# A change to a kernel

A Trainium2 kernel in Tile. Each change is traced through the code before it is run; then its result is given, and at the end why.

## The inputs

From the reference program:

~~~python
D_MODEL = 1024
BATCH = 1
SEQ = 256
DEPTH = 1
HEAD_DIM = 64
BLOCK = 128
DIL_PATTERNS = ((128, 1), (512, 4), (2048, 16))
N_DIL_GROUPS = 3
DIL_HEADS_PER_GROUP = 8
DIL_HEADS = N_DIL_GROUPS * DIL_HEADS_PER_GROUP
DIL_WIDTH = DIL_HEADS * HEAD_DIM
DIL_MERGED = DIL_HEADS_PER_GROUP * HEAD_DIM
SWA_WINDOW = 128
SWA_Q_HEADS = 16
SWA_KV_HEADS = 2
SWA_Q_WIDTH = SWA_Q_HEADS * HEAD_DIM
SWA_KV_WIDTH = SWA_KV_HEADS * HEAD_DIM
IN_WIDTHS = (DIL_WIDTH, DIL_WIDTH, DIL_WIDTH, SWA_Q_WIDTH, SWA_KV_WIDTH, SWA_KV_WIDTH, D_MODEL, D_MODEL)
IN_WIDTH = sum(IN_WIDTHS)
MOE_GROUPS = 4
EXPERTS_PER_GROUP = 8
N_EXPERTS = MOE_GROUPS * EXPERTS_PER_GROUP
TOP_K = 2
D_EXPERT = 512
RMS_EPS = 1e-6
kernel_name = 'hybrid_dilated_swa_sink_hiermoe_block'
_drawn_inputs = setup_inputs
def setup_inputs(seed: int = 0) -> dict:
    key = jax.random.key(seed)
    ks = jax.random.split(key, 20)
    f32 = jnp.float32
    def nrm(k, shape, fan_in):
        return jax.random.normal(k, shape, f32) * (fan_in ** -0.5)
    return {
        'x': jax.random.normal(ks[0], (BATCH, SEQ, D_MODEL), f32),
        'g_mix': 1.0 + 0.05 * jax.random.normal(ks[1], (DEPTH, D_MODEL), f32),
        'w_in': nrm(ks[2], (DEPTH, D_MODEL, IN_WIDTH), D_MODEL),
        'sinks': jax.random.normal(ks[3], (DEPTH, SWA_Q_HEADS), f32),
        'w_br_dil': nrm(ks[4], (DEPTH, DIL_MERGED, D_MODEL), DIL_MERGED),
        'w_br_swa': nrm(ks[5], (DEPTH, SWA_Q_WIDTH, D_MODEL), SWA_Q_WIDTH),
        'w_out': nrm(ks[6], (DEPTH, D_MODEL, D_MODEL), D_MODEL),
        'g_ffn': 1.0 + 0.05 * jax.random.normal(ks[7], (DEPTH, D_MODEL), f32),
        'w_group': nrm(ks[8], (DEPTH, D_MODEL, MOE_GROUPS), D_MODEL),
        'b_group': 0.01 * jax.random.normal(ks[9], (DEPTH, MOE_GROUPS), f32),
        'w_router': nrm(ks[10], (DEPTH, D_MODEL, N_EXPERTS), D_MODEL),
        'b_router': 0.01 * jax.random.normal(ks[11], (DEPTH, N_EXPERTS), f32),
        'w_e_gate': nrm(ks[12], (DEPTH, N_EXPERTS, D_MODEL, D_EXPERT), D_MODEL),
        'w_e_up': nrm(ks[13], (DEPTH, N_EXPERTS, D_MODEL, D_EXPERT), D_MODEL),
        'w_e_down': nrm(ks[14], (DEPTH, N_EXPERTS, D_EXPERT, D_MODEL), D_EXPERT),
        'g_final': 1.0 + 0.05 * jax.random.normal(ks[15], (D_MODEL,), f32),
    }
def setup_inputs(seed=0):
    import zlib
    import numpy as np
    out = dict(_drawn_inputs(seed))
    spreads = {}
    factors = {'b_group': 6.28, 'b_router': 3.94}
    for name, (base, spread) in spreads.items():
        noise = np.random.default_rng([zlib.crc32(name.encode()), seed]).standard_normal(out[name].shape)
        drawn = base * np.exp(spread * noise) if base else spread * noise
        out[name] = __import__('jax').numpy.asarray(drawn.astype(out[name].dtype))
    for name, factor in factors.items():
        out[name] = (out[name] * factor).astype(out[name].dtype)
    return out
~~~

## The kernel

This version passes the check below. Parts that the changes do not touch are left out, as marked.

~~~python
from contextlib import ExitStack
import numpy as np
import concourse.bass as bass
import concourse.tile as tile
from concourse import mybir
from concourse._compat import with_exitstack
F32 = mybir.dt.float32
F32R = mybir.dt.float32r
I32 = mybir.dt.int32
U32 = mybir.dt.uint32
AF = mybir.ActivationFunctionType
ALU = mybir.AluOpType
AX = mybir.AxisListType
P = 128
T = 256
D = 1024
NT = T // P
NK = D // P
EPS = 1e-6
# ... lines 20 to 30 stand in the diff
    d0 = p - c[:, :P]
    d1 = p + P - c
    def dist(delta, unit, back, ratio):
        ok = (delta >= 0) & (delta % unit == 0) & (delta <= back * unit)
        return np.where(ok, delta * ratio, BIG)
    ratio = [2.0 ** (-8.0 * g / 3.0) for g in range(3)]
    cols = [dist(d0, u, b, r) for u, b, r in zip(DIL_UNITS, DIL_BACK, ratio)]
    cols += [dist(d1, u, b, r) for u, b, r in zip(DIL_UNITS, DIL_BACK, ratio)]
    cols += [dist(d0, 1, 127, 1.0), dist(d1, 1, 127, 1.0)]
    big = np.concatenate(cols, axis=1)
# ... lines 41 to 47 stand in the diff
    qd = np.stack([-0.125 / _sig_dil(2 * a + half) for a in range(4)], axis=1)
    qs = np.stack([-0.125 / _sig_swa(2 * a + half) for a in range(8)], axis=1)
    small = np.concatenate([ident, tri, ones, count, eidx, gwt, qd, qs], axis=1)
    return small.astype(np.float32), big.astype(np.float32)
# ... lines 52 to 55 left out
C_ID, C_TRI, C_ONE, C_CNT, C_EIX, C_GWT, C_QD, C_QS = 0, 128, 256, 384, 512, 544, 548, 552
C_SMALL = 560
B_DIL0, B_DIL1, B_SWA0, B_SWA1 = 0, 384, 1152, 1280
C_BIG = 1536
@with_exitstack
def tile_hybrid_block(
    ctx: ExitStack,
    tc: tile.TileContext,
    x, g_mix, w_in, sinks, w_br_dil, w_br_swa, w_out, g_ffn, w_group, b_group,
    w_router, b_router, w_e_gate, w_e_up, w_e_down, g_final, c_small, c_big, out,
):
    nc = tc.nc
    x, w_in, out = x[0], w_in[0], out[0]
    w_br_dil, w_br_swa, w_out = w_br_dil[0], w_br_swa[0], w_out[0]
    w_group, w_router = w_group[0], w_router[0]
# ... lines 71 to 88 stand in the diff
    warm = sb.tile([P, 2], F32, tag="warm", name="warm")
    nc.gpsimd.memset(warm[:, 0:1], 1.0)
    nc.gpsimd.memset(warm[:, 1:2], EPS)
    eps = warm[:, 1:2]
    wout = sb.tile([P, 1], F32, tag="wout", name="wout")
# ... lines 94 to 100 stand in the diff
            src, k0, nk, c0, ncol = self.items[self.n]
            s = self.free.pop(0)
# ... lines 103 to 109 stand in the diff
            self.tiles[self.n] = (t, s)
            self.n += 1
    units = []
    items = []
    def unit(src, nk, c0, ncol, kind, arg=None):
        first = len(items)
        for k0 in range(0, nk, 4):
            items.append((src, k0, min(4, nk - k0), c0, ncol))
        units.append(dict(first=first, nk=nk, ncol=ncol, kind=kind, arg=arg))
    for g in range(3):
        unit(w_in, 8, O_QD + 512 * g, 512, "qd", g)
        unit(w_in, 8, O_KD + 512 * g, 512, "kd", g)
        unit(w_in, 8, O_VD + 512 * g, 512, "vd", g)
    unit(w_in, 8, O_KS, 256, "kvs")
    for j in range(2):
        unit(w_in, 8, O_QS + 512 * j, 512, "qs", j)
    for j in range(2):
        unit(w_in, 8, O_GD + 512 * j, 512, "gd", j)
    for j in range(2):
        unit(w_in, 8, O_GS + 512 * j, 512, "gs", j)
    for j in range(2):
        unit(w_br_dil, 4, 512 * j, 512, "brd", j)
    for j in range(2):
        unit(w_br_swa, 8, 512 * j, 512, "brs", j)
    for j in range(2):
# ... lines 135 to 158 stand in the diff
        u, kp = conv_next
        if u >= len(units):
            return
        un = units[u]
        n, half = un["first"] + kp // 2, kp % 2
        while stream.n <= n:
            stream.load()
# ... lines 166 to 172 stand in the diff
        V.tensor_tensor(out=w[:, 1, :, :ncol], in0=r, in1=w[:, 0, :, :ncol].bitcast(F32), op=ALU.subtract)
        wtiles[(u, kp)] = w
        last = kp == un["nk"] // 2 - 1
        if half == 1 or last:
            stream.free.append(s)
            stream.load()
        conv_next[:] = [u + 1, 0] if last else [u, kp + 1]
    convert.count = 0
    small = {}
    def sm(name, shape, dt=F32):
        return sb.tile(shape, dt, tag=name, name=name)
    gps = bank("T", [P, 512], "gps")
    PE.transpose(gps[:, 0:8], grow, ident[0:8, 0:8])
    for r in range(2):
        PE.transpose(gps[:, 8 + 4 * r:12 + 4 * r], frow[:, r::2], ident[0:4, 0:4])
# ... lines 188 to 192 left out
        A.activation(dst, ssq, AF.Sqrt, scale=1.0 / D, bias=eps)
# ... lines 194 to 200 left out
    V.tensor_tensor_reduce(out=ht[:, 1, :], in0=xt[:, 1, :], in1=xt[:, 1, :], scale=1.0, scalar=0.0,
                           op0=ALU.mult, op1=ALU.add, accum_out=ssq[:, 1:2])
    for t in range(NT):
        rstd_of(rs0[:, t:t + 1], ssq[:, t:t + 1])
    V.tensor_scalar(ht[:, 0, :], xt[:, 0, :], rs0[:, 0:1], None, op0=ALU.mult)
    A.activation(ht[:, 1, :], xt[:, 1, :], AF.Copy, scale=rs0[:, 1:2])
    for kq in range(4):
        pt = bank(("T", "V")[kq % 2], [P, 2, T], f"hps{kq}")
        for t in range(NT):
            for kk in range(2):
                k = 2 * kq + kk
                PE.transpose(pt[:, kk, t * P:(t + 1) * P], ht[:, t, k * P:(k + 1) * P], ident)
        for kk in range(2):
            k = 2 * kq + kk
            A.activation(hT_hi[:, k, :], pt[:, kk, :], AF.Copy, scale=gcol[:, k:k + 1])
# ... lines 216 to 231 stand in the diff
        bankn[0] ^= 1
        return bank(f"A{bankn[0]}", [P, 512], f"acc{acc.n}")
    acc.n = 0
    def three(o, a_hi, a_lo, b_hi, b_lo, start, stop):
        mm(o, a_hi, b_hi, start, False)
        mm(o, a_lo, b_hi, False, False)
        mm(o, a_hi, b_lo, False, stop)
    flip = [0]
    def copy_any(dst, src):
        flip[0] ^= 1
        if flip[0]:
            V.tensor_copy(dst, src)
        else:
            A.copy(dst, src)
    def evac(un, half, o):
        kind, arg = un["kind"], un["arg"]
# ... lines 248 to 262 stand in the diff
                V.tensor_copy(vs[t], tp[:, t * P:(t + 1) * P])
        elif kind in ("qs", "qd"):
            for cc in range(2):
                c = 2 * half + cc
                if kind == "qs":
                    dst, col = qs[:, 4 * arg + c, :], cs[:, C_QS + 4 * arg + c:C_QS + 4 * arg + c + 1]
                else:
                    dst, col = qk[arg][:, 0, c, :], cs[:, C_QD + c:C_QD + c + 1]
                V.tensor_scalar(dst, ov[:, cc, :], col, None, op0=ALU.mult)
        elif kind == "kd":
            A.copy(qk[arg][:, 1, 2 * half:2 * half + 2, :], ov)
        elif kind == "vd":
# ... lines 275 to 287 stand in the diff
            x2 = late["x2"]
            V.tensor_tensor(
                out=x2[:, half, 2 * arg:2 * arg + 2, :, :].rearrange("p k r c -> p k c r"),
                in0=o.rearrange("p (k c r) -> p k c r", k=2, r=2),
                in1=late["x"][:, half, 512 * arg:512 * arg + 512].rearrange("p (k c r) -> p k c r", k=2, r=2),
                op=ALU.add)
    def unit_steps(u):
        un = units[u]
        nkp = un["nk"] // 2
        kind = un["kind"]
        npass = 1 if kind == "kvs" else 2
        for half in range(npass):
            acc.n += 1
            o = acc()
            for kp in range(nkp):
# ... lines 303 to 336 left out
    def softmax(pt_, parts, sinkcols=None):
# ... lines 338 to 343 left out
        for i, (s, dist, scale, init) in enumerate(parts):
# ... lines 345 to 347 left out
            V.tensor_tensor_reduce(out=v, in0=s, in1=dist, scale=float(scale), scalar=init,
                                   op0=ALU.add, op1=ALU.min, accum_out=nm[:, i:i + 1])
            A.activation(v, v, AF.Exp, bias=nm[:, i:i + 1], scale=-1.0, accum_out=den[:, i:i + 1])
            views.append(v)
        if sinkcols is not None:
            es = sb.tile([P, 4], F32, tag="es", name=f"es{softmax.n}")
            V.tensor_tensor(out=es.rearrange("p (h q) -> p h q", h=2),
                            in0=nm.rearrange("p (h q) -> p h q", h=2),
                            in1=sinkcols.unsqueeze(2).to_broadcast([P, 2, 2]), op=ALU.add)
            A.activation(es, es, AF.Exp)
            V.tensor_tensor(out=den, in0=den, in1=es, op=ALU.add)
        V.reciprocal(den[:, 0:n], den[:, 0:n])
        for i, v in enumerate(views):
            V.tensor_scalar(v, v, den[:, i:i + 1], None, op0=ALU.mult)
    softmax.n = 0
    nsink = sm("nsink", [P, 16])
# ... lines 364 to 370 stand in the diff
            mm(sc[:, b, P:P + T], qs[r, a, P:T], kx[kv][r, :], True, True)
        pp = sb.tile([P, 1152], F32, tag=f"P{a % 2}", name=f"sp{a}")
        parts = []
        for b in range(2):
            h = 2 * a + b
            parts.append((sc[:, b, 0:P], cb[:, B_SWA0:B_SWA0 + P], _sig_swa(h), nsink[:, h:h + 1]))
            parts.append((sc[:, b, P:P + T], cb[:, B_SWA1:B_SWA1 + T], _sig_swa(h), nsink[:, h:h + 1]))
        softmax(pp, parts, sink[:, 2 * a:2 * a + 2])
        yield
        pT = sb.tile([P, 1152], F32, tag=f"PT{a % 2}", name=f"spT{a}")
        for b in range(2):
            tp = bank("T", [P, 512], f"stp{a}_{b}")
# ... lines 383 to 389 stand in the diff
            mm(o[r, 0:T], vs[0][:, 64 * kv:64 * kv + 64], pT[:, 384 * b:384 * b + T], True, False)
        for b in range(2):
            r = slice(64 * b, 64 * b + 64)
            mm(o[r, P:T], vs[1][:, 64 * kv:64 * kv + 64], pT[:, 384 * b + T:384 * b + 384], False, True)
        ys_hi, ys_lo = late["ys_hi"], late["ys_lo"]
        A.copy(ys_hi[:, a, :], o[:, 0:T])
        V.tensor_tensor(out=ys_lo[:, a, :], in0=o[:, 0:T], in1=ys_hi[:, a, :].bitcast(F32), op=ALU.subtract)
        yield
# ... lines 398 to 405 stand in the diff
            mm(s1[:, g * T:(g + 1) * T], qk[g][r, 0, a, P:T], qk[g][r, 1, a, :], True, True)
        pp = sb.tile([P, 1152], F32, tag=f"P{i % 2}", name=f"dp{i}")
        softmax(pp, [(s0[:, 0:384], cb[:, B_DIL0:B_DIL0 + 384], _sig_dil(i), BIG),
                     (s1[:, 0:768], cb[:, B_DIL1:B_DIL1 + 768], _sig_dil(i), BIG)])
        yield
        pT = sb.tile([P, 1152], F32, tag=f"PT{i % 2}", name=f"dpT{i}")
        for g in range(3):
            tp = bank("T", [P, 512], f"dtp{i}_{g}")
            PE.transpose(tp[:, 0:P], pp[:, g * P:(g + 1) * P], ident)
# ... lines 415 to 421 stand in the diff
        for g in range(3):
            hc = slice((g * 8 + i) * 64, (g * 8 + i) * 64 + 64)
            mm(o[r, 0:T], vd[0][:, hc], pT[:, 384 * g:384 * g + T], g == 0, False)
            mm(o[r, P:T], vd[1][:, hc], pT[:, 384 * g + T:384 * g + 384], False, g == 2)
        if b == 1:
# ... lines 427 to 440 stand in the diff
        live = True
        for _ in main:
            credit += ratio
            while live and credit >= 1.0:
                credit -= 1.0
                live = next(side, "end") != "end"
        while live:
            live = next(side, "end") != "end"
    def steps_of(kinds):
        for u, un in enumerate(units):
            if un["kind"] in kinds:
                yield from unit_steps(u)
    chunk_items = []
    for e in range(NE):
        for k2 in range(4):
# ... lines 456 to 466 stand in the diff
                    t[:, j * 1024:(j + 1) * 1024],
                    src[e, 256 * i:256 * (i + 1), :].rearrange("(p r) c -> p (r c)", r=2))
        else:
            eng.dma_start(
                t.rearrange("p (c o) -> p c o", c=2),
                w_e_down[e, 256 * i:256 * (i + 1), :].rearrange("(c p) o -> p c o", p=P))
    def next_slot(name):
        nchunk[0] += 1
        return slot(ring[(nchunk[0] - 1) % len(ring)], [P, 2048], name)
    def prefetch(n):
        for _ in range(n):
            m = nchunk[0]
            if m >= len(chunk_items):
                return
            e, what, i = chunk_items[m]
            t = next_slot(f"ew{m}")
            fill(t, e, what, i)
            chunks[(e, what, i)] = t
    rs2 = sm("rs2", [P, 2])
    ss2 = sm("ss2", [P, 2, 2])
    gate = sm("gate", [P, NT, NE])
    asg = sm("asg", [P, NT, NE])
    pos = sm("pos", [P, NT, NE])
    rt = {}
    def route_half(t, hh):
        x2 = late["x2"]
        if hh == 0:
            rt["x2T", t] = sb.tile([P, 1152], F32, tag=f"PT{t}", name=f"x2T{t}")
            rt["junk", t] = sb.tile([P, 1152], F32, tag=f"P{t}", name=f"junk{t}")
        x2T, junk = rt["x2T", t], rt["junk", t]
        A.activation(junk[:, 0:512], x2[:, t, 2 * hh:2 * hh + 2].rearrange("p k r c -> p (k r c)"), AF.Square,
                     accum_out=ss2[:, t, hh:hh + 1])
        tp = bank(("T", "V")[hh], [P, 512], f"xtp{t}_{hh}")
        for j in range(4):
            kr = 4 * hh + j
            PE.transpose(tp[:, j * P:(j + 1) * P], x2[:, t, kr // 2, kr % 2, :], ident)
        V.tensor_copy(x2T[:, hh * 512:hh * 512 + 256], tp[:, 0:256])
        A.copy(x2T[:, hh * 512 + 256:hh * 512 + 512], tp[:, 256:512])
    def route_rstd(t):
        V.tensor_tensor(out=ss2[:, t, 0:1], in0=ss2[:, t, 0:1], in1=ss2[:, t, 1:2], op=ALU.add)
# ... lines 507 to 513 stand in the diff
    def route_pick(t):
        lg = sm(f"lg{t}", [P, NG + NE])
        V.scalar_tensor_tensor(out=lg, in0=rt["lp", t][:, 0:NG + NE], scalar=rs2[:, t:t + 1], in1=rb,
                               op0=ALU.mult, op1=ALU.add)
        gm = sm(f"gm{t}", [P, 8])
        oh = sm(f"oh{t}", [P, 8])
        V.tensor_reduce(gm[:, 0:1], lg[:, 0:NG], axis=AX.X, op=ALU.max)
        V.scalar_tensor_tensor(out=oh[:, 0:4], in0=lg[:, 0:NG], scalar=gm[:, 0:1], in1=cs[:, C_GWT:C_GWT + 4],
                               op0=ALU.is_ge, op1=ALU.mult)
        V.tensor_reduce(gm[:, 1:2], oh[:, 0:4], axis=AX.X, op=ALU.max)
        V.tensor_scalar(oh[:, 4:8], oh[:, 0:4], gm[:, 1:2], -BIG, op0=ALU.not_equal, op1=ALU.mult)
        me = sm(f"me{t}", [P, NE])
        V.tensor_tensor(out=me.rearrange("p (g e) -> p g e", g=NG),
                        in0=lg[:, NG:].rearrange("p (g e) -> p g e", g=NG),
                        in1=oh[:, 4:8].unsqueeze(2).to_broadcast([P, NG, 8]), op=ALU.add)
# ... lines 529 to 537 left out
        V.scalar_tensor_tensor(out=asg[:, t, :], in0=eix, scalar=f8[:, 1:2], in1=a1, op0=ALU.is_equal, op1=ALU.add)
# ... lines 539 to 544 left out
        V.scalar_tensor_tensor(out=pos[:, t, :], in0=pp_[:, 0:NE], scalar=1.0, in1=asg[:, t, :], op0=ALU.add, op1=ALU.mult)
        rt["pick", t] = (lg, gm, oh, t8, a1)
    def route_gates(t):
        lg, gm, oh, t8, a1 = rt["pick", t]
        wv = sm(f"wv{t}", [P, 8])
        V.tensor_scalar(gm[:, 2:3], gm[:, 0:1], -1.0, None, op0=ALU.mult)
        A.activation(oh[:, 0:4], lg[:, 0:NG], AF.Exp, bias=gm[:, 2:3], accum_out=wv[:, 0:1])
        V.tensor_tensor(out=wv[:, 1:2], in0=t8[:, 1:2], in1=t8[:, 0:1], op=ALU.subtract)
        A.activation(wv[:, 2:3], wv[:, 1:2], AF.Exp)
        V.scalar_tensor_tensor(out=wv[:, 3:4], in0=wv[:, 2:3], scalar=1.0, in1=wv[:, 0:1], op0=ALU.add, op1=ALU.mult)
        V.reciprocal(wv[:, 4:5], wv[:, 3:4])
        V.tensor_tensor(out=wv[:, 5:6], in0=wv[:, 4:5], in1=wv[:, 2:3], op=ALU.mult)
        a2 = sm(f"a2{t}", [P, NE])
        V.tensor_tensor(out=a2, in0=asg[:, t, :], in1=a1, op=ALU.subtract)
        V.tensor_scalar(a1, a1, wv[:, 4:5], None, op0=ALU.mult)
# ... lines 560 to 585 stand in the diff
        if i == 9:
            route_half(0, 0)
        elif i == 10:
# ... lines 589 to 602 left out
    prefetch(11)
    overi = sm("overi", [1, 1], I32)
    gov = sm("gov", [P, NT, NE])
    def count():
        cp = bank("V", [P, 512], "cnt")
        for t in range(NT):
            mm(cp[:, 0:NE], cs[:, C_ONE:C_ONE + P], asg[:, t, :], t == 0, t == NT - 1)
        cmax = sm("cmax", [P, 1])
        over = sm("over", [P, 1])
        V.tensor_reduce(cmax, cp[:, 0:NE], axis=AX.X, op=ALU.max)
        V.tensor_scalar(over, cmax, float(CAP), None, op0=ALU.is_gt)
# ... lines 614 to 636 stand in the diff
                in0=g.rearrange("p (j c) -> p j c", j=4),
                in1=fcol.rearrange("p k r -> p (k r)")[:, 4 * hh:4 * hh + 4].unsqueeze(2).to_broadcast([P, 4, P]),
                op=ALU.mult)
            yield
    def scatter_matrix(e):
        dd = ws[e % 2][:, 256:512].rearrange("p (t s) -> p t s", t=NT)
        for t in range(NT):
            V.tensor_scalar(dd[:, t, :], cs[:, C_CNT:C_CNT + P], pos[:, t, e:e + 1], None, op0=ALU.is_equal)
        cp_ = bank("T", [P, 512], f"ct{e}")
        for t in range(NT):
            PE.transpose(cp_[:, t * P:(t + 1) * P], dd[:, t, :], ident)
        for t in range(NT):
            mm(cp_[:, T:T + 1], dd[:, t, :], gate[:, t, e:e + 1], t == 0, t == NT - 1)
        ct = sb.tile([P, T], F32R, tag=f"ct{e % 2}", name=f"cts{e}")
        gsl = sb.tile([P, 1], F32, tag=f"gsl{e % 2}", name=f"gsl{e}")
        V.tensor_copy(ct, cp_[:, 0:T])
        V.tensor_copy(gsl, cp_[:, T:T + 1])
# ... lines 654 to 700 stand in the diff
        rv = nc.values_load(overi[0:1, 0:1], min_val=0, max_val=1)
        keys = sorted(k for k in chunks)[-6:]
        tl = [chunks[k] for k in keys]
        with tc.If(rv > 0):
            h2T, wg, wd0, wd1, misc = tl[0], tl[1], tl[2], tl[3], tl[4]
            dg = misc[:, 0:256]
            aT = misc[:, 256:1280].rearrange("p (j t) -> p j t", j=4)
            ysc = misc[:, 1280:1792]
            gc = misc[:, 1792:1794]
            sgl = misc[:, 1794:2048]
            for t in range(NT):
                V.tensor_scalar(dg[:, t * P:(t + 1) * P], ident, rs2[:, t:t + 1], None, op0=ALU.mult)
            for kr in range(8):
                o = bank("T", [P, 512], f"ov{kr}")
                for t in range(NT):
                    mm(o[:, t * P:(t + 1) * P], x2[:, t, kr // 2, kr % 2, :], dg[:, t * P:(t + 1) * P], True, True)
                V.tensor_scalar(h2T[:, kr * T:(kr + 1) * T], o[:, 0:T], fcol[:, kr // 2, kr % 2:kr % 2 + 1], None,
                                op0=ALU.mult)
            wgv = wg.rearrange("p (u k r c) -> p u k r c", u=2, k=4, r=2)
            with tc.For_i(0, NE, 1) as e:
# ... lines 721 to 733 stand in the diff
                    o = bank("T", [P, 512], f"og{j}")
                    for u in range(2):
                        for kr in range(8):
                            mm(o[:, u * T:(u + 1) * T], wgv[:, u, kr // 2, kr % 2, :], h2T[:, kr * T:(kr + 1) * T],
                               kr == 0, kr == 7)
                    A.activation(aT[:, j, :], o[:, 0:T], AF.Silu)
                    V.tensor_tensor(out=aT[:, j, :], in0=aT[:, j, :], in1=o[:, T:2 * T], op=ALU.mult)
                for t in range(NT):
                    for g in range(2):
                        o = bank("V", [P, 512], f"od{t}{g}")
                        for c in range(4):
# ... lines 745 to 751 stand in the diff
        for _ in range(n):
            next(g, None)
    GENERAL_AT = 16
    for _ in gather(0):
        pass
    for t in range(NT):
        route_gates(t)
    count()
    fin = gat = iter(())
# ... lines 761 to 776 stand in the diff
        cts[e] = scatter_matrix(e)
        run(fin)
        run(gat)
        run(fin)
        prefetch(2)
# ... lines 782 to 800 stand in the diff
    import concourse.bacc as bacc
    from concourse.bass_utils import run_bass_kernel_spmd
    nc = bacc.Bacc("TRN2", target_bir_lowering=False, num_devices=1)
    arrays, args = {}, []
    def given(name, a):
        a = np.ascontiguousarray(a)
        arrays[name] = a
        args.append(nc.dram_tensor(name, a.shape, mybir.dt.from_np(a.dtype), kind="ExternalInput").ap())
# ... lines 809 to 813 left out
    args.append(nc.dram_tensor("out_0_dram", inputs["x"].shape, F32, kind="ExternalOutput").ap())
# ... lines 815 to 818 left out
~~~

## The check

Each version is built for the chip and then run in the instruction-level simulator with its race detector on. The run must end, and the outputs must be finite and agree with the reference within bounds. A version can fail by a data race, a semaphore race, a deadlock, NaN or inf, wrong values, a read of memory that it has not written, or a refusal by the build. The simulator fills memory that was never written with NaN and refuses most reads of bytes that still belong to an earlier tile. Tile gives a tile its slot at its first write; tiles of one tag take their slots in the order in which the code first writes them, while other ready work may be reordered; a deadlock over slots is found when the kernel is built.

## Change 1, to the kernel above

~~~diff
--- before.py
+++ after.py
@@ -20,11 +20,13 @@
 NE = 32
 NG = 4
 HID = 512
-CAP = 64
+CAP = 32
+REP = P // CAP
 DIL_UNITS = (1, 4, 16)
 DIL_BACK = (128, 128, 128)
 O_QD, O_KD, O_VD, O_QS, O_KS, O_VS, O_GD, O_GS = 0, 1536, 3072, 4608, 5632, 5760, 5888, 6912
 BIG = 1e30
+NSLOT = 22
 def _constants():
     p = np.arange(P)[:, None]
     c = np.arange(2 * P)[None, :]
@@ -41,7 +43,7 @@
     ident = np.eye(P)
     tri = (p < np.arange(P)[None, :]).astype(np.float64)
     ones = np.ones((P, P))
-    count = np.tile(np.arange(1, CAP + 1)[None, :], (P, 2))
+    count = np.tile(np.arange(1, CAP + 1)[None, :], (P, REP))
     eidx = np.tile(np.arange(NE)[None, :], (P, 1))
     gwt = np.tile(np.array([8.0, 4.0, 2.0, 1.0])[None, :], (P, 1))
     half = np.arange(P) // 64
@@ -71,18 +73,19 @@
     w_e_gate, w_e_up, w_e_down = w_e_gate[0], w_e_up[0], w_e_down[0]
     sb = ctx.enter_context(tc.tile_pool(name="sb", bufs=1))
     ps = ctx.enter_context(tc.tile_pool(name="ps", bufs=1, space=bass.MemoryType.PSUM))
-    V, A, PE = nc.vector, nc.scalar, nc.tensor
+    V, A, PE, SP = nc.vector, nc.scalar, nc.tensor, nc.sync
     def slot(i, shape, name, dt=F32):
         return sb.tile(shape, dt, tag=f"s{i}", name=name)
+    quad = ps.tile([P, 4, 512], F32, tag="quad", name="quad")
     def bank(tag, shape, name):
         return ps.tile(shape, F32, tag=tag, name=name)
     def mm(o, lhsT, rhs, start, stop):
         PE.matmul(o, lhsT, rhs, start=start, stop=stop, skip_group_check=True)
     xt = slot(0, [P, NT, D], "xt")
     for t in range(NT):
-        nc.sync.dma_start(xt[:, t, :], x[t * P:(t + 1) * P, :])
+        SP.dma_start(xt[:, t, :], x[t * P:(t + 1) * P, :])
     cs = sb.tile([P, C_SMALL], F32, tag="cs", name="cs")
-    nc.sync.dma_start(cs, c_small)
+    SP.dma_start(cs, c_small)
     ident = cs[:, C_ID:C_ID + P]
     grow = sb.tile([8, P], F32, tag="ct1", name="grow")
     frow = sb.tile([4, 2 * P], F32, tag="ct0", name="frow")
@@ -94,7 +97,7 @@
     A.activation(wout, warm[:, 0:1], AF.Sqrt)
     class Stream:
         def __init__(self, items):
-            self.items, self.tiles, self.n, self.free = items, {}, 0, [18, 19, 20, 21]
+            self.items, self.tiles, self.n, self.free = items, {}, 0, [16, 17, 18, 19]
         def load(self):
             if self.n >= len(self.items):
                 return
@@ -103,7 +106,7 @@
             t = slot(s, [P, 4, 512], f"w{self.n}")
             step = 2 if self.n == 0 else nk
             for j in range(0, nk, step):
-                nc.sync.dma_start(
+                SP.dma_start(
                     t[:, j:j + step, :ncol],
                     src[(k0 + j) * P:(k0 + j + step) * P, c0:c0 + ncol].rearrange("(k p) c -> p k c", p=P),
                 )
@@ -135,24 +138,24 @@
         unit(w_out, 8, 512 * j, 512, "out", j)
     stream = Stream(items)
     stream.load()
-    nc.sync.dma_start(grow, g_mix[0].rearrange("(k p) -> k p", p=P))
-    nc.sync.dma_start(frow, g_ffn[0].rearrange("(k c) -> k c", c=2 * P))
+    SP.dma_start(grow, g_mix[0].rearrange("(k p) -> k p", p=P))
+    SP.dma_start(frow, g_ffn[0].rearrange("(k c) -> k c", c=2 * P))
     for _ in range(3):
         stream.load()
-    cb = slot(13, [P, C_BIG], "cb")
-    nc.sync.dma_start(cb, c_big)
+    cb = slot(9, [P, C_BIG], "cb")
+    SP.dma_start(cb, c_big)
     sink = sb.tile([P, 16], F32, tag="sink", name="sink")
-    nc.sync.dma_start(sink, sinks[0:1, :].to_broadcast([P, 16]))
+    SP.dma_start(sink, sinks[0:1, :].to_broadcast([P, 16]))
     wr = sb.tile([P, 4, 2, NG + NE], F32, tag="wr", name="wr")
     with nc.allow_non_contiguous_dma(reason="router weights: rows of 16 and 128 bytes, once"):
         for k2 in range(4):
-            nc.sync.dma_start(
+            SP.dma_start(
                 wr[:, k2, :, 0:NG], w_group[k2 * 256:(k2 + 1) * 256, :].rearrange("(p r) c -> p r c", r=2))
-            nc.sync.dma_start(
+            SP.dma_start(
                 wr[:, k2, :, NG:], w_router[k2 * 256:(k2 + 1) * 256, :].rearrange("(p r) c -> p r c", r=2))
     rb = sb.tile([P, NG + NE], F32, tag="rb", name="rb")
-    nc.sync.dma_start(rb[:, 0:NG], b_group[0:1, :].to_broadcast([P, NG]))
-    nc.sync.dma_start(rb[:, NG:], b_router[0:1, :].to_broadcast([P, NE]))
+    SP.dma_start(rb[:, 0:NG], b_group[0:1, :].to_broadcast([P, NG]))
+    SP.dma_start(rb[:, NG:], b_router[0:1, :].to_broadcast([P, NE]))
     conv_next = [0, 0]
     wtiles = {}
     def convert():
@@ -166,7 +169,7 @@
         raw, s = stream.tiles[n]
         nk = 2
         ncol = un["ncol"]
-        w = slot(14 + convert.count % 4, [P, 2, 2, 512], f"wh{u}_{kp}", F32R)
+        w = slot(12 + convert.count % 4, [P, 2, 2, 512], f"wh{u}_{kp}", F32R)
         convert.count += 1
         r = raw[:, 2 * half:2 * half + nk, :ncol]
         A.copy(w[:, 0, :, :ncol], r)
@@ -216,16 +219,14 @@
             V.scalar_tensor_tensor(
                 out=hT_lo[:, k, :], in0=pt[:, kk, :], scalar=gcol[:, k:k + 1],
                 in1=hT_hi[:, k, :].bitcast(F32), op0=ALU.mult, op1=ALU.subtract)
-    gd = slot(4, [P, 8, T], "gd")
-    gs = slot(5, [P, 8, T], "gs")
-    qk = [slot(6 + g, [P, 2, 4, T], f"qk{g}") for g in range(3)]
-    vd = [slot(9 + t, [P, 1536], f"v{t}") for t in range(NT)]
+    qk = [slot(4 + g, [P, 2, 4, T], f"qk{g}") for g in range(3)]
+    vd = [slot(7 + t, [P, 1536], f"v{t}") for t in range(NT)]
     kxt = sb.tile([P, 2, T], F32, tag="yh", name="kx")
     vst = sb.tile([P, 2, P], F32, tag="yl", name="vs")
     kx = [kxt[:, j, :] for j in range(2)]
     vs = [vst[:, t, :] for t in range(NT)]
-    qs = slot(11, [P, 8, T], "qs")
-    yd = slot(12, [P, 2, 4, T], "yd", F32R)
+    qs = slot(10, [P, 8, T], "qs")
+    yd = slot(11, [P, 2, 4, T], "yd", F32R)
     late = {}
     bankn = [0]
     def acc():
@@ -248,15 +249,15 @@
         ov = o.rearrange("p (c t) -> p c t", c=2)
         if kind in ("gd", "gs"):
             c = 4 * arg + 2 * half
-            copy_any((gd if kind == "gd" else gs)[:, c:c + 2, :], ov)
+            copy_any(late[kind][:, c:c + 2, :], ov)
         elif kind == "kvs":
             vT = sb.tile([P, T], F32, tag="ct0", name="vT")
             A.copy(kx[0][0:64, :], ov[0:64, 0, :])
             A.copy(kx[1][64:128, :], ov[64:128, 0, :])
             V.tensor_copy(vT, ov[:, 1, :])
-            nc.sync.dma_start(kx[0][64:128, :], kx[0][0:64, :])
-            nc.sync.dma_start(kx[1][0:64, :], kx[1][64:128, :])
-            tp = bank("V", [P, 512], "vsT")
+            SP.dma_start(kx[0][64:128, :], kx[0][0:64, :])
+            SP.dma_start(kx[1][0:64, :], kx[1][64:128, :])
+            tp = bank("T", [P, 512], "vsT")
             for t in range(NT):
                 PE.transpose(tp[:, t * P:(t + 1) * P], vT[:, t * P:(t + 1) * P], ident)
             for t in range(NT):
@@ -275,13 +276,14 @@
             A.copy(vd[half][:, 512 * arg:512 * arg + 512], o)
         elif kind == "brd":
             c = 4 * arg + 2 * half
-            V.tensor_tensor(out=gd[:, c:c + 2, :], in0=gd[:, c:c + 2, :], in1=ov, op=ALU.mult)
+            g = late["gd"][:, c:c + 2, :]
+            V.tensor_tensor(out=g, in0=g, in1=ov, op=ALU.mult)
         elif kind == "brs":
             c = 4 * arg + 2 * half
             m_hi, m_lo = late["m_hi"], late["m_lo"]
-            g = gs[:, c:c + 2, :]
+            g = late["gs"][:, c:c + 2, :]
             V.tensor_tensor(out=g, in0=g, in1=ov, op=ALU.mult)
-            V.tensor_tensor(out=g, in0=g, in1=gd[:, c:c + 2, :], op=ALU.add)
+            V.tensor_tensor(out=g, in0=g, in1=late["gd"][:, c:c + 2, :], op=ALU.add)
             A.copy(m_hi[:, c:c + 2, :], g)
             V.tensor_tensor(out=m_lo[:, c:c + 2, :], in0=g, in1=m_hi[:, c:c + 2, :].bitcast(F32), op=ALU.subtract)
         elif kind == "out":
@@ -364,7 +366,7 @@
     V.tensor_scalar(nsink, sink, -1.0, None, op0=ALU.mult)
     def swa_pair(a):
         kv = a // 4
-        sc = bank(f"S{a % 2}", [P, 2, 512], f"ssc{a}")
+        sc = quad[:, 2 * (a % 2):2 * (a % 2) + 2, :]
         for b in range(2):
             r = slice(64 * b, 64 * b + 64)
             mm(sc[:, b, 0:P], qs[r, a, 0:P], kx[kv][r, 0:P], True, True)
@@ -383,7 +385,7 @@
             for j in range(3):
                 PE.transpose(tp[:, j * P:(j + 1) * P], pp[:, 384 * b + j * P:384 * b + (j + 1) * P], ident)
             copy_any(pT[:, 384 * b:384 * b + 384], tp[:, 0:384])
-        yield
+            yield
         o = bank("V", [P, 512], f"spv{a}")
         for b in range(2):
             r = slice(64 * b, 64 * b + 64)
@@ -398,8 +400,8 @@
     def dil_slot(i):
         a, b = i // 2, i % 2
         r = slice(64 * b, 64 * b + 64)
-        s0 = bank("S0", [P, 2, 512], f"ds0_{i}").rearrange("p b c -> p (b c)")
-        s1 = bank("S1", [P, 2, 512], f"ds1_{i}").rearrange("p b c -> p (b c)")
+        s0 = quad[:, 0, :]
+        s1 = quad[:, 1:3, :].rearrange("p b c -> p (b c)")
         for g in range(3):
             mm(s0[:, g * P:(g + 1) * P], qk[g][r, 0, a, 0:P], qk[g][r, 1, a, 0:P], True, True)
         for g in range(3):
@@ -415,7 +417,7 @@
             for j in range(2):
                 PE.transpose(tp[:, (j + 1) * P:(j + 2) * P], pp[:, 384 + g * T + j * P:384 + g * T + (j + 1) * P], ident)
             copy_any(pT[:, 384 * g:384 * g + 384], tp[:, 0:384])
-        yield
+            yield
         if b == 0:
             late["dpv"] = bank("V", [P, 512], f"dpv{a}")
         o = late["dpv"]
@@ -427,14 +429,23 @@
             A.copy(yd[:, 0, a, :], o[:, 0:T])
             V.tensor_tensor(out=yd[:, 1, a, :], in0=o[:, 0:T], in1=yd[:, 0, a, :].bitcast(F32), op=ALU.subtract)
         yield
-    def pipelined(gens):
+    def pipelined(gens, parts):
         gens = list(gens)
         n = len(gens)
         for i in range(n + 2):
-            for lag in range(3):
-                j = i - lag
-                if 0 <= j < n:
-                    next(gens[j])
+            if i < n:
+                next(gens[i])
+                yield
+            mid = gens[i - 1] if 0 < i <= n else None
+            if mid:
+                next(mid)
+                yield
+            if i >= 2:
+                for _ in gens[i - 2]:
+                    yield
+            if mid:
+                for _ in range(parts - 1):
+                    next(mid)
                     yield
     def interleave(main, side, ratio):
         credit = 0.0
@@ -456,11 +467,11 @@
             chunk_items.append((e, 0, k2))
         for h in range(2):
             chunk_items.append((e, 1, h))
-    ring = [1, 8, 9, 11, 13, 12, 6, 7, 4, 5, 20, 21, 18, 19, 14, 15, 16, 17, 2, 3, 10]
+    ring = [1] + list(range(20, NSLOT)) + [7, 8, 10, 9, 4, 5, 6, 18, 19, 16, 17, 12, 13, 14, 15, 2, 3, 11]
     chunks = {}
     nchunk = [0]
     def fill(t, e, what, i, eng=None):
-        eng = eng or nc.sync
+        eng = eng or SP
         if what == 0:
             for j, src in enumerate((w_e_gate, w_e_up)):
                 eng.dma_start(
@@ -507,7 +518,7 @@
         rstd_of(rs2[:, t:t + 1], ss2[:, t, 0:1])
     def route_logits(t, hh):
         if hh == 0:
-            rt["lp", t] = bank(f"S{t}", [P, 2, 512], f"lp{t}")[:, 0, :]
+            rt["lp", t] = quad[:, t, :]
         lp, x2T = rt["lp", t], rt["x2T", t]
         for kr in range(4 * hh, 4 * hh + 4):
             mm(lp[:, 0:NG + NE], x2T[:, kr * P:(kr + 1) * P], wr[:, kr // 2, kr % 2, :], kr == 0, kr == 7)
@@ -560,26 +571,28 @@
         V.scalar_tensor_tensor(out=gate[:, t, :], in0=a2, scalar=wv[:, 5:6], in1=a1, op0=ALU.mult, op1=ALU.add)
     for _ in range(4):
         convert()
+    prefetch(NSLOT - 19)
     for _ in steps_of(("qd", "kd", "vd")):
         pass
-    prefetch(1)
-    interleave(steps_of(("kvs", "qs", "gd")), pipelined(dil_slot(i) for i in range(8)), 24.0 / 34.0)
+    late["gd"] = slot(0, [P, 8, T], "gd")
+    interleave(steps_of(("kvs", "qs", "gd")), pipelined((dil_slot(i) for i in range(8)), 3), 40.0 / 34.0)
     prefetch(2)
-    late["x"] = slot(10, [P, NT, D], "x_again")
-    nc.sync.dma_start(late["x"], x.rearrange("(t p) d -> p t d", p=P))
-    A.activation(gd, gd, AF.Sigmoid)
-    late["ys_hi"] = slot(6, [P, 8, T], "ys_hi", F32R)
-    late["ys_lo"] = slot(7, [P, 8, T], "ys_lo", F32R)
+    A.activation(late["gd"], late["gd"], AF.Sigmoid)
+    late["ys_hi"] = slot(4, [P, 8, T], "ys_hi", F32R)
+    late["ys_lo"] = slot(5, [P, 8, T], "ys_lo", F32R)
+    late["gs"] = slot(6, [P, 8, T], "gs")
     V.tensor_tensor(out=wr, in0=wr, in1=fcol.unsqueeze(3).to_broadcast([P, 4, 2, NG + NE]), op=ALU.mult)
-    interleave(steps_of(("gs", "brd")), pipelined(swa_pair(a) for a in range(8)), 24.0 / 23.0)
-    prefetch(3)
-    A.activation(gs, gs, AF.Sigmoid)
+    interleave(steps_of(("gs", "brd")), pipelined((swa_pair(a) for a in range(8)), 2), 32.0 / 23.0)
+    prefetch(2)
+    A.activation(late["gs"], late["gs"], AF.Sigmoid)
     A.activation(wout, warm[:, 0:1], AF.Sqrt)
+    late["x"] = slot(11, [P, NT, D], "x_again")
+    SP.dma_start(late["x"], x.rearrange("(t p) d -> p t d", p=P))
     late["m_hi"] = slot(2, [P, 8, T], "m_hi", F32R)
     late["m_lo"] = slot(3, [P, 8, T], "m_lo", F32R)
     for _ in steps_of(("brs",)):
         pass
-    prefetch(4)
+    prefetch(3)
     late["x2"] = x2 = slot(0, [P, NT, 4, 2, P], "x2")
     outs = steps_of(("out",))
     for i, _ in enumerate(outs):
@@ -614,23 +627,26 @@
         V.tensor_copy(overi, over[0:1, :])
         V.scalar_tensor_tensor(out=gov, in0=pos, scalar=float(CAP), in1=gate, op0=ALU.is_gt, op1=ALU.mult)
     ws = [sb.tile([P, 1152], F32, tag=f"P{i}", name=f"ws{i}") for i in range(2)]
-    yacc = [bank(f"S{t}", [P, 2, 512], f"yacc{t}") for t in range(NT)]
+    yacc = quad.rearrange("p g (t c) -> p g t c", t=NT)
     xeT = {}
     started = [False]
     def gather(e0):
-        dp = ws[(e0 // 2) % 2][:, 0:256]
-        xe = sb.tile([P, 1152], F32, tag=f"PT{(e0 // 2) % 2}", name=f"xe{e0}")
+        q = e0 // REP % 2
+        dp = ws[q][:, 0:256].rearrange("p (t s) -> p t s", t=NT)
+        xe = sb.tile([P, 1152], F32, tag=f"PT{q}", name=f"xe{e0}")
         for t in range(NT):
-            for ee in range(2):
-                V.tensor_scalar(dp[:, t * 128 + ee * 64:t * 128 + ee * 64 + 64], cs[:, C_CNT:C_CNT + 64],
-                                pos[:, t, e0 + ee:e0 + ee + 1], rs2[:, t:t + 1], op0=ALU.is_equal, op1=ALU.mult)
-        xeT[e0 // 2] = xe
+            V.tensor_tensor(
+                out=dp[:, t, :].rearrange("p (e s) -> p e s", e=REP),
+                in0=cs[:, C_CNT:C_CNT + P].rearrange("p (e s) -> p e s", e=REP),
+                in1=pos[:, t, e0:e0 + REP].unsqueeze(2).to_broadcast([P, REP, CAP]), op=ALU.is_equal)
+            V.tensor_scalar(dp[:, t, :], dp[:, t, :], rs2[:, t:t + 1], None, op0=ALU.mult)
+        xeT[e0 // REP] = xe
         for hh in range(2):
             g = bank("TV"[hh] if e0 == 0 else "T", [P, 512], f"ga{e0}_{hh}")
             for t in range(NT):
                 for j in range(4):
                     kr = 4 * hh + j
-                    mm(g[:, j * P:(j + 1) * P], x2[:, t, kr // 2, kr % 2, :], dp[:, t * 128:t * 128 + 128],
+                    mm(g[:, j * P:(j + 1) * P], x2[:, t, kr // 2, kr % 2, :], dp[:, t, :],
                        t == 0 and j == 0, t == NT - 1)
             V.tensor_tensor(
                 out=xe[:, hh * 512:(hh + 1) * 512].rearrange("p (j c) -> p j c", j=4),
@@ -654,47 +670,48 @@
         return ct, gsl
     def gateup(e):
         gu = bank(f"A{e % 2}", [P, 512], f"gu{e}")
-        xe = xeT[e // 2]
+        xe = xeT[e // REP]
+        s0 = (e % REP) * CAP
         for k2 in range(4):
             w = chunks[(e, 0, k2)].rearrange("p (u r c) -> p u r c", u=2, r=2)
             for r in range(2):
                 kr = 2 * k2 + r
-                for j in range(2):
-                    mm(gu[64 * j:64 * j + 64, :], xe[:, kr * P + (e % 2) * 64:kr * P + (e % 2) * 64 + 64],
-                       w[:, :, r, 256 * j:256 * j + 256], kr == 0, kr == 7)
+                for j in range(REP):
+                    mm(gu[CAP * j:CAP * j + CAP, 0:256], xe[:, kr * P + s0:kr * P + s0 + CAP],
+                       w[:, :, r, P * j:P * j + P], kr == 0, kr == 7)
             if k2 == 3:
-                ac = ws[e % 2][:, 512:768]
-                A.activation(ac, gu[:, 0:256], AF.Silu)
-                V.tensor_tensor(out=ac, in0=ac, in1=gu[:, 256:512], op=ALU.mult)
+                ac = ws[e % 2][:, 512:640]
+                A.activation(ac, gu[:, 0:P], AF.Silu)
+                V.tensor_tensor(out=ac, in0=ac, in1=gu[:, P:2 * P], op=ALU.mult)
                 acts[e] = ac
             yield
     acts = {}
     def finish(e):
         ac = acts.pop(e)
         tp = bank("T", [P, 512], f"atp{e}")
-        for b in range(2):
-            PE.transpose(tp[:, b * P:(b + 1) * P], ac[:, b * P:(b + 1) * P], ident)
-        aT = ws[e % 2][:, 768:1024]
-        V.tensor_copy(aT, tp[:, 0:256])
+        PE.transpose(tp[:, 0:P], ac, ident)
+        aT = ws[e % 2][:, 640:768]
+        V.tensor_copy(aT, tp[:, 0:P])
         yield
         dn = bank("V", [P, 512], f"dn{e}")
         for c in range(4):
-            j, b = c // 2, c % 2
             w = chunks[(e, 1, c // 2)].rearrange("p (c o) -> p c o", c=2)
-            for g in range(2):
-                mm(dn[64 * g:64 * g + 64, :], aT[:, b * P + 64 * j:b * P + 64 * j + 64],
-                   w[:, c % 2, 512 * g:512 * g + 512], c == 0, c == 3)
+            for g in range(REP):
+                mm(dn[CAP * g:CAP * g + CAP, 0:256], aT[:, CAP * c:CAP * c + CAP],
+                   w[:, c % 2, 256 * g:256 * g + 256], c == 0, c == 3)
         ct, gsl = cts.pop(e)
-        y_hi = sb.tile([P, 512], F32R, tag="yh", name=f"y_hi{e}")
-        y_lo = sb.tile([P, 512], F32R, tag="yl", name=f"y_lo{e}")
-        A.activation(y_hi, dn, AF.Copy, scale=gsl)
-        V.scalar_tensor_tensor(out=y_lo, in0=dn, scalar=gsl, in1=y_hi.bitcast(F32), op0=ALU.mult, op1=ALU.subtract)
+        y_hi = sb.tile([P, 256], F32R, tag="yh", name=f"y_hi{e}")
+        y_lo = sb.tile([P, 256], F32R, tag="yl", name=f"y_lo{e}")
+        A.activation(y_hi, dn[:, 0:256], AF.Copy, scale=gsl)
+        V.scalar_tensor_tensor(out=y_lo, in0=dn[:, 0:256], scalar=gsl, in1=y_hi.bitcast(F32),
+                               op0=ALU.mult, op1=ALU.subtract)
         yield
         for t in range(NT):
-            for g in range(2):
-                r = slice(64 * g, 64 * g + 64)
-                for i, yy in enumerate((y_hi, y_lo)):
-                    mm(yacc[t][:, g, :], ct[r, t * P:(t + 1) * P], yy[r, :], False, e == NE - 1 and i == 1)
+            for i, yy in enumerate((y_hi, y_lo)):
+                for g in range(REP):
+                    r = slice(CAP * g, CAP * g + CAP)
+                    mm(yacc[:, g, t, :], ct[r, t * P:(t + 1) * P], yy[r, :],
+                       False, e == NE - 1 and i == 1)
         yield
     cts = {}
     def general():
@@ -721,13 +738,13 @@
                 for t in range(NT):
                     V.tensor_copy(gc[:, t:t + 1], gov[:, t, bass.ds(e, 1)])
                 for i, wd in enumerate((wd0, wd1)):
-                    nc.sync.dma_start(
+                    SP.dma_start(
                         wd.rearrange("p (c o) -> p c o", c=2),
                         w_e_down[bass.ds(e, 1), 256 * i:256 * (i + 1), :].rearrange("a (c p) o -> p (a c) o", p=P))
                 for j in range(4):
                     for u, src in enumerate((w_e_gate, w_e_up)):
                         for k2 in range(4):
-                            nc.sync.dma_start(
+                            SP.dma_start(
                                 wgv[:, u, k2],
                                 src[bass.ds(e, 1), 256 * k2:256 * (k2 + 1), j * P:(j + 1) * P].rearrange(
                                     "a (p r) c -> p (a r) c", r=2))
@@ -745,7 +762,8 @@
                             wd = (wd0, wd1)[c // 2].rearrange("p (c o) -> p c o", c=2)
                             mm(o, aT[:, c, t * P:(t + 1) * P], wd[:, c % 2, 512 * g:512 * g + 512], c == 0, c == 3)
                         V.tensor_scalar(ysc, o, gc[:, t:t + 1], None, op0=ALU.mult)
-                        mm(yacc[t][:, g, :], ident, ysc, False, False)
+                        for q in range(2):
+                            mm(yacc[:, 2 * g + q, t, :], ident, ysc[:, 256 * q:256 * q + 256], False, False)
             for k, t in zip(keys, tl):
                 fill(t, *k)
     def run(g, n=1):
@@ -761,16 +779,15 @@
     for e in range(NE):
         if e == GENERAL_AT:
             general()
-        if e % 2 == 0 and e + 2 < NE:
-            gat = gather(e + 2)
+        if e % REP == 0 and e + REP < NE:
+            gat = gather(e + REP)
         gu = gateup(e)
         run(gu)
         run(fin)
         if e == 0:
             for t in range(NT):
-                for g in range(2):
-                    mm(yacc[t][:, g, :], ident, x2[:, t, 2 * g:2 * g + 2, :, :].rearrange("p k r c -> p k c r"),
-                       True, False)
+                for g in range(REP):
+                    mm(yacc[:, g, t, :], ident, x2[:, t, g, :, :].rearrange("p r c -> p c r"), t == 0, False)
         run(gu, 3)
         prefetch(4)
         fin = finish(e)
@@ -782,19 +799,20 @@
         if e == NE - 1:
             A.activation(wout, warm[:, 0:1], AF.Sqrt)
             gf = next_slot("gf")
-            nc.sync.dma_start(gf[:, 0:D], g_final.rearrange("(a d) -> a d", a=1).to_broadcast([P, D]))
+            SP.dma_start(gf[:, 0:D], g_final.rearrange("(a d) -> a d", a=1).to_broadcast([P, D]))
     run(fin)
     zq = next_slot("zq")
     zo = next_slot("zo")
     for t in range(NT):
-        y = yacc[t].rearrange("p g c -> p (g c)")
-        A.activation(zq[:, t * D:(t + 1) * D], y, AF.Square, accum_out=ss2[:, t, 0:1])
+        A.activation(zq[:, t * D:(t + 1) * D].rearrange("p (g c) -> p g c", g=4), yacc[:, :, t, :], AF.Square, accum_out=ss2[:, t, 0:1])
         rstd_of(rs2[:, t:t + 1], ss2[:, t, 0:1])
         for g in range(2):
             c = slice(t * D + g * 512, t * D + g * 512 + 512)
-            V.scalar_tensor_tensor(out=zo[:, c], in0=yacc[t][:, g, :], scalar=rs2[:, t:t + 1],
-                                   in1=gf[:, g * 512:g * 512 + 512], op0=ALU.mult, op1=ALU.mult)
-            nc.sync.dma_start(out[t * P:(t + 1) * P, g * 512:(g + 1) * 512], zo[:, c])
+            V.scalar_tensor_tensor(
+                out=zo[:, c].rearrange("p (g c) -> p g c", g=2), in0=yacc[:, 2 * g:2 * g + 2, t, :],
+                scalar=rs2[:, t:t + 1], in1=gf[:, g * 512:g * 512 + 512].rearrange("p (g c) -> p g c", g=2),
+                op0=ALU.mult, op1=ALU.mult)
+            SP.dma_start(out[t * P:(t + 1) * P, g * 512:(g + 1) * 512], zo[:, c])
 _INS = ["x", "g_mix", "w_in", "sinks", "w_br_dil", "w_br_swa", "w_out", "g_ffn", "w_group", "b_group",
         "w_router", "b_router", "w_e_gate", "w_e_up", "w_e_down", "g_final"]
 def kernel(**inputs):
~~~

### Trace

1. The diff, hunk by hunk.
- `CAP` 64→32, `REP = 4`, `NSLOT = 22`; `count` is tiled 4×32 and stays 128 wide.
- New PSUM tile `quad` [P,4,512], 4 banks, replacing tags S0 and S1; `SP` is an alias.
- Stream slots 16–19, convert slots 12–15, `cb` slot 9, qk 4–6, vd 7–8, qs 10, yd 11.
- `gd` and `gs` become late tiles in slots 0 and 6; `vsT` moves from bank V to T.
- `sc`, `s0`, `s1`, `lp` and `yacc` become views of `quad`.
- `yield` moves inside the transpose loops; `pipelined` is rewritten with `parts`; ratios change.
- New `ring`, prefetch counts 3,2,2,3; ys_hi 4, ys_lo 5, x_again 11.
- `gather`, `gateup` and `finish` work on 32-wide slots; the yacc seed, `general` and the tail are re-indexed.

2. Space. PSUM holds quad (4 banks) plus T, V, A0, A1, so 8 banks, as before. SBUF slots are 0..21, as before; `y_hi` and `y_lo` shrink, and their tags still carry `kxt` [P,2,256] and `vst`. No growth.

3. Generators. `dil_slot` yields once after softmax, three times in the transposes, and once at the end. At step i, `next(gens[i])` runs the scores, `next(mid)` runs transpose 0 of i−1, `for _ in gens[i - 2]` drains the PV stage, and `parts - 1` = 2 further calls finish the transposes of i−1. At i=8 mid is gens[7]; at i=9 mid is None and gens[7] drains. `swa_pair` has 1+2+1 yields with `parts` 2. No `next` call meets an exhausted generator.
Tags: PT{(i−1)%2} and PT{(i−2)%2} differ, and PT of i−1 was last read by the PV of i−3, drained at step i−1. P{i%2} was last read by the transposes of i−2, finished at step i−1. `dpv{a}` stays on V across b=0 and b=1; `vsT` now sits on T, where each tile is written and copied out within one step, so V is free of a second owner.

4. Slots against the ring. ring = [1,20,21,7,8,10,9,4,5,6,18,19,16,17,12,13,14,15,2,3,11], 21 entries.
- `prefetch(3)` takes 1,20,21. Slots 20 and 21 have no other user. The owner of slot 1 (presumably `ht`) is in left-out lines; the ring began with 1 before.
- `prefetch(2)` after the dilated phase takes 7,8, where `vd` is finished.
- `prefetch(2)` after the SWA phase takes 10 (`qs`) and 9 (`cb`), both last read in `swa_pair`.
- `prefetch(3)` after brs takes 4,5,6; ys_hi, ys_lo and gs are last read by brs.
- `prefetch(11)` takes the remaining 11, total 21, after the out steps release m_hi, m_lo and x_again.
Question: does `x_again` in slot 11 displace a live `yd`? Its DMA is written after the interleave that runs every brd step. Can that DMA block stream loads on SP that brd needs? Those loads were issued earlier in program order. `gd` in slot 0 follows `xt`, whose reads end with `ht`; `x2` takes slot 0 after brs has read `gd`. `gs` in slot 6 follows qk[2]. Every late name is assigned before its `steps_of`.

5. Score banks. SWA: a even uses banks 0,1 and a odd banks 2,3; head b sits in its own bank, so rows 0:64 and 64:128 within a pair never share one, and each matmul is `True, True`. Dilated: `s0` is bank 0 columns 0:384; `s1` covers banks 1,2, with g=0,1 in bank 1 and g=2 at 512:768 in bank 2, so no output crosses a bank. Slot i+1 uses the other row half on the same banks, but its writes overlap bytes that softmax i reads, so they wait on VectorE, which waited on the earlier matmuls. At the first SWA pair the same chain holds through the last dilated softmax and the later reads.

6. Gather. `dp[:, t, e*32+s]` compares `count` (1..32 repeated) with `pos[:, t, e0+e]`. For e0 = 0,4,…,28, q alternates 0,1. `gather(e+4)` at e=0 fills PT1 while PT0 serves e=0..3; at e=4 it fills PT0 after gateup(3) is complete; at e=28 no gather starts. One `run(gat)` per trip consumes the two halves over trips e and e+1. `dp` in ws columns 0:256 is disjoint from `dd` 256:512, `ac` 512:640 and `aT` 640:768.

7. Gateup and finish. For j=0..3, `gu[32j:32j+32, 0:256]` receives gate and up hidden columns 128j.., each in its own quadrant with `start` at kr=0. The Trainium skill, PSUM — Partial Sum Buffer, states that a first matmul clears the written bits over the whole bank on the quadrants it writes, so these four groups are independent. `ac[32j+s, c]` is hidden 128j+c; the transpose gives `aT[c, 32j+s]`. Chunk h, sub-row c%2 holds down rows 128c+p, matching `aT[:, 32c:32c+32]`. `dn[32g.., 0:256]` is output columns 256g.., and only 0:256 is read. `ct` and `gsl` repeat over the four quadrants through `count`. Outputs start at partitions 0, 32, 64, 96; the Trainium skill, TensorE: Matmul & The Clock Gate, lists all four as tile positions and reports a 4×4 packing, though it also marks one weight bus for quadrant 3 as unsupported. How the builder treats partition 96 is not printed.

8. The accumulator. `yacc[:, g, t, :]` is bank g, columns 256t..256t+256. The seed uses `t == 0` as start: t=0 clears the bank's bits and writes 0:256, and t=1 finds its bits clear and overwrites the stale scores in 256:512. Later matmuls with start False add. The seed order `p r c -> p c r` gives column 2c+r, the natural order. The suspicion of two groups clearing each other is closed by that flag.

9. Row tiles into yacc. In `finish`, row tile g (partitions 32g) writes only bank g, in the order i then g. Question: can two different row tiles hit one bank with only queue order between them? The full-height seed at e=0 is followed by gateup matmuls; finish(0)'s scatter waits on `y_hi`. `general` writes full-height inside its own block, and `run(fin)` for e=15 comes after it. Between scatter matmuls, bank g always sees row tile g, so no conflict arises.

10. Overflow. 512 assignments over 32 experts average 16; with scaled biases some expert plausibly exceeds 32, so `general` may now run. `keys[-6:]` at e=16: prefetch totals 21+96=117 chunks, and sorted keys end at (18,1,0),(18,1,1),(19,0,0..2) plus (18,0,3), all unread and refilled by `fill`. `gov` holds gates for `pos > CAP`, exactly the tokens the one-hot misses. Shapes: `sgl` is unused, `ysc` quarters go to banks 2g+q, natural columns. `h2T` row kr uses partition p as input row 256k+2p+r, matching `wgv`. In `og{j}`, u=0 finishes before u=1 starts, so the bank clear loses nothing. `fin` of e=15 is pending only its last stage, on `ct`, `y_hi`, `y_lo`, untouched by the block. The dynamic index `bass.ds(e, 1)` is unchanged.

11. Tail. The Square reads `yacc[:, :, t, :]` across four banks into `p g c`, column 256g+c; the stores use banks 2g, 2g+1. ScalarE and VectorE reading one bank is serialized by Tile within the single tile `quad`.

12. Forecast. No certain fault appears in the printed lines. The riskiest new access is the shared-bank accumulator, closed by `t == 0` in the seed and by one row tile per bank. The remaining risks, in order, are a builder refusal of base partition 96 and the overflow branch now executing. The version is expected to pass.

Verdict before the run: it passes the check (chance of passing: 66 in 100).

### Result

The version passed the check.

## Why change 1 passed

A near version failed with a data race:

~~~text
PsumBankConflict: PSUM bank conflict (core 0): PE WRITE(yacc0_3202) and the earlier PE WRITE(yacc0_3202) both use PSUM bank 4, partitions 0-31, and nothing orders them: the earlier instruction is PE instruction #2172 and engine PE is only synchronized with PE instructions through #2164. PSUM collision: two Tensor Engine matmuls from different row tiles (stationary operands at SBUF partitions 0 and 32, tiling mode 32x128) write the same PSUM bank quadrant (partitions 0-127 and 0-127) without ordering. The PE array runs different row tiles of one tiling mode concurrently; on trn2 this is NRT error 1004 (PSUM_COLLISION) at 4 or more fp32 columns per matmul and silently wrong sums at 1-2 columns [cut]
~~~

From that version to this one (the hunks that bear on the fault; 5 others are left out):

~~~diff
--- before.py
+++ after.py
@@ -77,4 +77,5 @@
     def slot(i, shape, name, dt=F32):
         return sb.tile(shape, dt, tag=f"s{i}", name=name)
+    quad = ps.tile([P, 4, 512], F32, tag="quad", name="quad")
     def bank(tag, shape, name):
         return ps.tile(shape, F32, tag=tag, name=name)
@@ -627,5 +628,5 @@
         V.scalar_tensor_tensor(out=gov, in0=pos, scalar=float(CAP), in1=gate, op0=ALU.is_gt, op1=ALU.mult)
     ws = [sb.tile([P, 1152], F32, tag=f"P{i}", name=f"ws{i}") for i in range(2)]
-    yacc = [bank(f"S{t}", [P, 2, 512], f"yacc{t}") for t in range(NT)]
+    yacc = quad.rearrange("p g (t c) -> p g t c", t=NT)
     xeT = {}
     started = [False]
@@ -710,5 +711,5 @@
                 for g in range(REP):
                     r = slice(CAP * g, CAP * g + CAP)
-                    mm(yacc[t][:, g // 2, (g % 2) * 256:(g % 2) * 256 + 256], ct[r, t * P:(t + 1) * P], yy[r, :],
+                    mm(yacc[:, g, t, :], ct[r, t * P:(t + 1) * P], yy[r, :],
                        False, e == NE - 1 and i == 1)
         yield
@@ -785,7 +787,6 @@
         if e == 0:
             for t in range(NT):
-                for g in range(2):
-                    mm(yacc[t][:, g, :], ident, x2[:, t, 2 * g:2 * g + 2, :, :].rearrange("p k r c -> p k c r"),
-                       True, False)
+                for g in range(REP):
+                    mm(yacc[:, g, t, :], ident, x2[:, t, g, :, :].rearrange("p r c -> p c r"), t == 0, False)
         run(gu, 3)
         prefetch(4)
~~~

The most fragile place is the scatter in `finish`. With `REP = 4`, the stationary operand `ct[r, ...]` starts at partitions 0, 32, 64, 96: four row tiles issued back to back, each writing all 128 output partitions. The deciding rule is in the Trainium skill, PSUM — Partial Sum Buffer: different row tiles must not write one bank at the same time, and software has to order them. The message agrees.

The near version wrote `yacc[t][:, g // 2, (g % 2) * 256:(g % 2) * 256 + 256]`, so g=0 and g=1 shared a bank. That matches the message: two writes to `yacc0_3202` in bank 4, stationary operands at partitions 0 and 32, with PE synchronized through #2164 while the earlier write is #2172. Disjoint columns do not separate them, and at 256 columns per matmul the message predicts error 1004 on trn2 (not run).

This version writes `yacc[:, g, t, :]` into the four-bank `quad`, so among the scatter matmuls bank g receives only row tile g. The kernel before the change had the same property, with two 64-row tiles and `yacc[t][:, g, :]`.

The new layout puts both `t` in each bank. The seed's start flag `t == 0` clears each bank's bits once, so t=1 overwrites and later matmuls add.

The trace in hindsight. Step 9 decided it: "bank g always sees row tile g" is the property that the near version lacked. Step 8 closed the risk that the shared banks add. The counts hold: 8 banks, 21 ring entries, 3+2+2+3+11 = 21 prefetches, 21+96 = 117 chunks.

Step 4 rested on left-out lines for the owner of slot 1, and step 10 guessed that some expert exceeds 32 tokens. The result settles step 7's doubt about partition 96 for the build and the simulator only; the chip is not run. It does not show whether `general` executed.

To carry over. When a change alters the row-tile height of matmuls issued back to back (here 64 to 32 partitions), list for each PSUM bank the start partitions of the stationary operands that write it; two row tiles of one tiling mode that write one bank and quadrant without ordering conflict even on disjoint columns. If the new layout keeps two accumulation groups open at once in one bank and quadrant, check that only the first matmul there carries the start flag.
